# A change to a kernel

A Trainium2 kernel in raw Bass. Each change is traced through the code before it is run; then its result is given, and at the end why.

## The inputs

From the reference program:

~~~python
D_MODEL = 1024
BATCH = 1
SEQ = 128
DEPTH = 2
DEC_BATCH = 1
DEC_SEQ = 512
PAST_LEN = 128
GRID_W = 64
NORM_EPS = 1e-6
M_HEADS = 4
M_DH = 128
M_W = M_HEADS * M_DH
M_CHUNK = 64
G_HEADS = 4
G_DH = 128
G_W = G_HEADS * G_DH
G_CHUNK = 64
CONV_K = 5
A_HEADS = 8
A_KV = 2
A_DH = 64
A_GROUP = A_HEADS // A_KV
A_QW = A_HEADS * A_DH
A_KW = A_KV * A_DH
WINDOW = 128
A_BLOCK = 128
W_LEN = A_BLOCK + 2 * WINDOW
A_SCALE = A_DH ** -0.5
ROPE_BASE = 10000.0
P_HEADS = 8
P_NKEYS = 128
P_EXPERTS = P_NKEYS * P_NKEYS
P_DQ = 256
P_TOPK = 16
P_TOKBLOCK = 128
IN_SPLITS = (M_W, M_W, M_W, 2 * M_HEADS, 2 * M_HEADS, M_W,
             3 * G_W, 2 * G_HEADS, 2 * G_HEADS, G_W,
             A_QW, A_KW, A_KW, 3 * D_MODEL)
N_IN = sum(IN_SPLITS)
kernel_name = "hybrid_mlstm_gdn_swa_peer_diffusion_step"
F32 = jnp.float32
~~~

The reference program's inputs, by name, type and shape:

~~~text
x_prompt: float32 [1, 128, 1024]
x_sample: float32 [1, 512, 1024]
state_mlstm_C: float32 [1, 2, 2, 4, 128, 128]
state_mlstm_n: float32 [1, 2, 2, 4, 128]
state_mlstm_m: float32 [1, 2, 2, 4]
state_gdn_S: float32 [1, 2, 2, 4, 128, 128]
cache_attn_k: float32 [1, 2, 128, 2, 64]
cache_attn_v: float32 [1, 2, 128, 2, 64]
c: float32 [1, 1024]
c_ctx: float32 [1024]
ada_w: float32 [2, 1024, 6144]
ada_b: float32 [2, 6144]
norm1_g: float32 [2, 1024]
norm2_g: float32 [2, 1024]
w_in: float32 [2, 1024, 7968]
m_ig_b: float32 [2, 2, 4]
m_fg_b: float32 [2, 2, 4]
m_norm_g: float32 [2, 512]
g_conv_w: float32 [2, 5, 1536]
g_A_log: float32 [2, 2, 4]
g_dt_bias: float32 [2, 2, 4]
g_norm_g: float32 [2, 128]
a_qnorm_g: float32 [2, 64]
a_knorm_g: float32 [2, 64]
a_sink: float32 [2, 8]
w_br_m: float32 [2, 512, 1024]
w_br_g: float32 [2, 512, 1024]
w_br_a: float32 [2, 512, 1024]
w_out: float32 [2, 1024, 1024]
p_wq: float32 [2, 1024, 2048]
p_keys: float32 [2, 8, 2, 128, 128]
p_u: float32 [2, 16384, 1024]
p_v: float32 [2, 16384, 1024]
~~~

## The kernel

This version passes the check below. Parts that the changes do not touch are left out, as marked.

~~~python
import itertools
import math
import numpy as np
import concourse.bass as bass
from concourse import mybir
from contextlib import ExitStack, contextmanager
P = 128
DM = 1024
KD = DM // P
DEPTH = 2
NT = 5
TOK = NT * P
NH = 4
DH = 128
EPS = 1e-6
O_MQ, O_MK, O_MV, O_MI, O_MO = 0, 512, 1024, 1536, 1552
O_GQKV, O_GA, O_GZ = 2064, 3600, 3616
O_AQ, O_GATE = 4128, 4896
N_IN = 7968
AH, AKV, ADH = 8, 2, 64
A_SCALE = ADH ** -0.5
PH, PK, PTOP = 8, 128, 16
# ... lines 23 to 28 left out
COFF = {}
_o = 0
for _n, _w in _LAYOUT:
    COFF[_n] = (_o, _w)
    _o += _w
NCONST = _o
# ... lines 35 to 69 left out
    before = np.where(col >= row, 0.0, -BIG)
    after = np.where(col <= row, 0.0, -BIG)
# ... lines 72 to 76 left out
def program(nc, A, outs, scratch):
# ... lines 78 to 83 left out
    AX = mybir.AxisListType
    mm = nc.tensor.matmul
    tr = nc.tensor.transpose
    ds = bass.ds
    V, S, G = nc.vector, nc.scalar, nc.gpsimd
# ... lines 89 to 93 left out
    with top:
        def sb(scope, name, shape, dt=f32):
            return scope.enter_context(nc.sbuf_tensor(name, shape, dt))
        def sem(name):
            s = stage_scope[-1].enter_context(nc.semaphore(name))
            stage_sems.append(s)
            return s
# ... lines 101 to 109 left out
                    def _(pool):
                        pool.dma_reset()
                        for s in stage_sems:
                            pool.sem_clear(s)
                stage_scope.pop()
        pb = [top.enter_context(nc.psum_tensor(f"pb{i}", [P, 512], f32)) for i in range(8)]
        x = sb(top, "x", [P, NT, DM])
        ident = sb(top, "identity", [P, P])[:, :]
# ... lines 118 to 124 left out
        v4 = lambda a: a.rearrange("p (h s) -> p h s", h=4)
# ... lines 126 to 128 left out
        def chain(name, eng):
            if name not in chain_sem:
                chain_sem[name], chain_at[name] = sem(f"{name}_chain"), 0
            def link(ins):
                chain_at[name] += 1
                ins.then_inc(chain_sem[name], 1)
                eng.wait_ge(chain_sem[name], chain_at[name])
            return link
# ... lines 137 to 144 left out
                def _(sp):
                    sp.dma_start(ident[:, :], A["consts"][:, COFF["ident"][0]:COFF["ident"][0] + P]).then_inc(s_con, 16)
                    sp.dma_start(x[:, 0, :], A["x_prompt"][0, :, :]).then_inc(s_x, 16)
                    sp.dma_start(x[:, 1:NT, :], A["x_sample"][0, :, :].rearrange("(t p) d -> p t d", p=P)).then_inc(s_x, 16)
                    sp.wait_ge(s_con, 16)
                    sp.wait_ge(s_x, 32)
                @block.vector
                def _(dve):
                    V.memset(lbase[:, :], 0.0).then_inc(s_lb, 1)
                    dve.wait_ge(s_lb, 1)
                @block.scalar
                def _(act):
                    act.dma_start(condT[:, :, 0], A["c_ctx"].rearrange("(k p) -> p k", p=P), allow_slow_non_contiguous=True).then_inc(s_cd, 16)
                    act.dma_start(condT[:, :, 1], A["c"][0, :].rearrange("(k p) -> p k", p=P), allow_slow_non_contiguous=True).then_inc(s_cd, 16)
                    act.wait_ge(s_cd, 32)
                    S.activation(condT[:, :, :], condT[:, :, :], ACT.Silu).then_inc(s_sil, 1)
        hT = hS = con = ones = lev = levT = sel = yT = alpha = betar = cols = decbc = None
        def layer(l):
# ... lines 163 to 165 left out
            with ExitStack() as mix:
# ... lines 167 to 171 left out
                yT = {}
# ... lines 173 to 180 left out
                g_O = sb(mix, "g_O", [P, NT, 512])
# ... lines 182 to 196 left out
        def stage_modulation(l):
            ada_in = [sem(f"ada_in{k}") for k in range(KD)]
            ada_b_in, ada_done, mod_done, mod_out, s_sq, s_ms, s_rt, s_rs = [sem("ada_" + n) for n in (
                "bias_in", "product", "mod_done", "mod_out", "squared", "mean_square", "root", "rstd")]
            NCH = 4
            with ExitStack() as st:
# ... lines 203 to 207 left out
                rows = lambda n: slice(32 * n, 32 * n + 2)
                with nc.Block() as block:
                    @block.sync
                    def _(sp):
                        for k in range(KD):
                            sp.dma_start(W[:, k, :], A["ada_w"][l, k * P:(k + 1) * P, 0:NCH * 512]).then_inc(ada_in[k], 16)
                        for n in range(NCH):
                            sp.wait_ge(mod_done, n + 1)
                            sp.dma_start(modd[:, n * 512:(n + 1) * 512], mod[rows(n), :]).then_inc(mod_out, 16)
                        sp.wait_ge(mod_out, 16 * NCH)
                    @block.gpsimd
                    def _(pool):
                        for n in range(NCH):
                            pool.dma_start(bias[rows(n), :], A["ada_b"][l, None, n * 512:(n + 1) * 512].to_broadcast([2, 512])).then_inc(ada_b_in, 16)
                            if n >= 2:
                                pool.dma_start(gains[rows(n), :], A["norm1_g"][l, None, (n - 2) * 512:(n - 1) * 512].to_broadcast([2, 512])).then_inc(ada_b_in, 16)
                        pool.wait_ge(ada_b_in, 16 * (NCH + 2))
                    @block.tensor
                    def _(pe):
                        for k in range(KD):
                            pe.wait_ge(ada_in[k], 16)
                            for n in range(NCH):
                                last = mm(pb[n][rows(n), :], condT[:, k, :], W[:, k, n * 512:(n + 1) * 512], start=(k == 0), stop=(k == KD - 1))
                                if k == KD - 1:
                                    last.then_inc(ada_done, 1)
                    @block.scalar
                    def _(act):
                        for t in range(NT):
                            if t >= 2:
                                act.wait_ge(s_sq, t - 1)
                            S.activation(junk[:, t % 2, :], x[:, t, :], ACT.Square, accum_out=stats[:, 0, t:t + 1]).then_inc(s_sq, 1)
                        act.wait_ge(s_ms, 1)
                        S.activation(stats[:, 1, 0:NT], stats[:, 2, 0:NT], ACT.Sqrt).then_inc(s_rt, 1)
# ... lines 241 to 256 left out
        def norm_first(l, h, AB, proj_sems, chunks, Wb, Ws, ahead):
            s_in, s_mul, s_h, s_tr, s_evA, s_evV, con_in = [sem("nrm_" + n) for n in ("in", "mul", "h", "tr", "evA", "evV", "con_in")]
            w_in, w_hi, w_lo = proj_sems[0], proj_sems[1], proj_sems[2]
# ... lines 260 to 273 left out
                def _(pool):
                    ahead["gpsimd"](pool)
                    pool.wait_ge(w_hi, 1)
                    G.tensor_tensor(Ws[0][1][:, :, :], Wb[0][:, :, :], Ws[0][0][:, :, :], ALU.subtract).then_inc(w_lo, 1)
                @block.scalar
                def _(act):
                    act.wait_ge(w_in[0], 16)
                    S.activation(Ws[0][0][:, :, :], Wb[0][:, :, :], ACT.Copy).then_inc(w_hi, 1)
                    for t in range(NT):
                        for j in range(2):
                            act.wait_ge(s_tr, 2 * t + j + 1)
                            S.activation(hS[0][:, 4 * j:4 * j + 4, t * P:(t + 1) * P], v4(pb[2 * (t % 2) + j][:, :]), ACT.Copy).then_inc(s_evA, 1)
# ... lines 286 to 310 left out
        def gate_rows(l, scope, rowbuf):
# ... lines 312 to 341 left out
            def sync_after(sp):
                sp.wait_ge(r_mm, 4)
                for d, (r, e) in enumerate(((0, P - 1), (64, 0))):
                    sp.dma_start(new_m[0, l, d, :].rearrange("(h o) -> h o", o=1), m_[r:r + 4, e:e + 1]).then_inc(r_mout, 16)
                sp.wait_ge(r_mout, 32)
            def gpsimd(pool):
# ... lines 348 to 356 left out
                for q in range(4):
                    d, isg = q // 2, q % 2
                    for j in range(2):
# ... lines 360 to 362 left out
                        G.tensor_copy(w1[j][:, :, 32 * q:32 * q + 4], soft).then_inc(r_wc, 1)
                        G.tensor_copy(w2[j][:, :, 32 * q:32 * q + 4], other).then_inc(r_wc, 1)
            def tensor_at(pe, i):
# ... lines 366 to 376 left out
                if 16 <= i < 16 + NT:
                    t = i - 16
                    if t >= 2:
                        pe.wait_ge(r_col, t - 1)
# ... lines 381 to 387 stand in the diff
                elif i == 4:
                    act.wait_ge(r_absz, 1)
                    S.activation(e_, e_, ACT.Exp, scale=-1.0).then_inc(r_exp, 1)
# ... lines 391 to 459 left out
        CW = 256
        def weight_buffers(scope, name, n_raw=3):
            return ([sb(scope, f"{name}_W{i}", [P, KD, CW]) for i in range(n_raw)],
                    [[sb(scope, f"{name}_W{part}{i}", [P, KD, CW], f32r) for part in ("hi", "lo")] for i in range(2)])
# ... lines 464 to 467 left out
        def project(name, chunks, jobs, beside=None, nb=8, begun=None):
            beside = beside or {}
            in_, hi, lo, done, evA, evV, first_hi, first_lo, first_in = begun or project_sems(name)
# ... lines 471 to 474 left out
            def run(l, Wb, Ws):
                n_raw = len(Wb)
                with nc.Block() as block:
# ... lines 478 to 497 left out
                    def _(pool):
                        if "gpsimd" in beside:
                            beside["gpsimd"](pool)
                        for n in range(1, len(chunks)):
                            W, (Wh, Wl) = Wb[n % n_raw], Ws[n % 2]
                            pool.wait_ge(hi, n + 1 - base)
                            G.tensor_tensor(Wl[:, :, :], W[:, :, :], Wh[:, :, :], ALU.subtract).then_inc(lo, 1)
# ... lines 505 to 507 left out
                    def _(pe):
                        if "tensor" in beside:
                            beside["tensor"](pe)
                        for i, (n, kind, c, tokens, pieces, func) in enumerate(jobs):
# ... lines 512 to 515 left out
                            if i >= nb:
                                pe.wait_ge(evA if on_act[i - nb] else evV,
                                           act_before[i - nb + 1] if on_act[i - nb] else i - nb + 1 - act_before[i - nb + 1])
                            ready = (lambda k: pe.wait_ge(first_lo, k // 4 + 1) if k % 4 == 0 else None) if i == 0 and base else None
                            if kind == "rows":
                                last = product(pb[i % nb][:, 0:CW], lambda a, k: hS[a][:, k, c * P:(c + 1) * P], lambda a, k: Ws[n % 2][a][:, k, :], KD, ready)
                            else:
# ... lines 523 to 528 stand in the diff
                            act.wait_ge(in_[n % n_raw], 16 * (n // n_raw + 1 - (base if n % n_raw == 0 else 0)))
                            if n >= 2:
                                act.wait_ge(done, last_job[n - 2] + 1)
                            S.activation(Ws[n % 2][0][:, :, :], Wb[n % n_raw][:, :, :], ACT.Copy).then_inc(hi, 1)
                        if not begun:
                            for j in range(2):
                                act.wait_ge(first_in[j], 16)
                                ks = slice(4 * j, 4 * j + 4)
                                S.activation(Ws[0][0][:, ks, :], Wb[0][:, ks, :], ACT.Copy).then_inc(first_hi, 1)
                        if "scalar_first" in beside:
                            beside["scalar_first"](act)
                        for i, (n, kind, c, tokens, pieces, func) in enumerate(jobs):
                            if n + 1 < len(chunks) and (i == 0 or jobs[i - 1][0] != n):
                                weights_hi(n + 1)
                            if on_act[i]:
                                act.wait_ge(done, i + 1)
                                for out, a, b in pieces:
                                    src = pb[i % nb][:, a:b] if len(out.shape) == 2 else pb[i % nb][:, a:b].rearrange("p (h s) -> p h s", s=P)
# ... lines 547 to 553 stand in the diff
                            for j in range(2):
                                dve.wait_ge(first_hi, j + 1)
                                ks = slice(4 * j, 4 * j + 4)
                                V.tensor_tensor(Ws[0][1][:, ks, :], Wb[0][:, ks, :], Ws[0][0][:, ks, :], ALU.subtract).then_inc(first_lo, 1)
                        if "vector" in beside:
                            beside["vector"](dve, evA)
                        for i, (n, kind, c, tokens, pieces, func) in enumerate(jobs):
# ... lines 561 to 568 left out
        def stage_mlstm(l):
            ada_in = [sem(f"ada_in{b}") for b in range(4)]
            ada_b_in, ada_done, ada_sum, ada_gain, ada_out = [sem("ada_" + n) for n in ("bias_in", "product", "bias_added", "gained", "out")]
            (m_st_in, m_zero, m_kt, m_ktev, m_D, m_KQ, m_dm, m_E, m_S, m_inter, m_is, m_intra, m_num, m_kw, m_upd, m_C, m_out, m_O) = [
                sem("m_" + n) for n in ("state_in", "zeroed", "k_transposed", "k_tokens", "D", "KQ", "masked", "E", "S", "inter",
                                        "inter_scaled", "intra", "num", "k_weighted", "update", "C", "state_out", "O")]
            with ExitStack() as st:
                qk = sb(st, "m_qk", [P, 8, TOK])
                qT, kT = qk[:, 0:4, :], qk[:, 4:8, :]
# ... lines 578 to 589 left out
                with ExitStack() as wst:
                    ahead, beside = gate_rows(l, wst, rowbuf)
# ... lines 592 to 597 left out
                O = sb(st, "m_O", [P, NT, 512])
# ... lines 599 to 797 left out
        def finish_mixer(which, l, O, gate, gain, width):
            s_in, s_gg, s_sq, s_ms, s_rt, s_y, s_tr, s_ev = [sem(f"fin_{n}") for n in (
                "gain_in", "gate_gained", "squared", "mean_square", "root", "gated", "transposed", "evac")]
            with ExitStack() as st:
                sq = sb(st, f"fin_sq{which}", [P, NT * 4, DH])
                g = sb(st, f"fin_g{which}", [P, width])
                ms = sb(st, f"fin_ms{which}", [P, NT * 4])
                Oh = O[:, :, :].rearrange("p t (h e) -> p (t h) e", h=4)
                with nc.Block() as block:
                    @block.sync
                    def _(sp):
                        sp.dma_start(g[:, :], gain[l, None, :].to_broadcast([P, width])).then_inc(s_in, 16)
                    @block.scalar
                    def _(act):
                        for t in range(NT):
                            S.activation(sq[:, 4 * t:4 * t + 4, :], Oh[:, 4 * t:4 * t + 4, :], ACT.Square).then_inc(s_sq, 1)
                        act.wait_ge(s_ms, 1)
                        S.activation(ms[:, :], ms[:, :], ACT.Sqrt).then_inc(s_rt, 1)
                        for t in range(NT):
                            act.wait_ge(s_tr, t + 1)
                            S.activation(yT[which][:, :, t * P:(t + 1) * P], v4(pb[t % 2][:, :]), ACT.Copy).then_inc(s_ev, 1)
                    @block.vector
                    def _(dve):
# ... lines 821 to 825 left out
                        V.tensor_scalar(ms[:, :], ms[:, :], 1.0 / DH, EPS, ALU.mult, ALU.add).then_inc(s_ms, 1)
                        dve.wait_ge(s_rt, 1)
                        link(V.reciprocal(ms[:, :], ms[:, :]))
                        for t in range(NT):
                            dve.wait_ge(s_gg, t + 1)
                            for h in range(4):
                                hs = slice(h * DH, (h + 1) * DH)
                                last = V.scalar_tensor_tensor(out=O[:, t, hs], in0=O[:, t, hs], scalar=ms[:, 4 * t + h:4 * t + h + 1], in1=gate[:, t, hs],
                                                              op0=ALU.mult, op1=ALU.mult)
                            last.then_inc(s_y, 1)
                    @block.gpsimd
                    def _(pool):
                        pool.wait_ge(s_in, 16)
                        for t in range(NT):
                            gt_ = gate[:, t, :]
                            if width == DH:
                                G.tensor_tensor(v4(gt_), v4(gt_), g[:, None, :].to_broadcast([P, 4, DH]), ALU.mult).then_inc(s_gg, 1)
                            else:
                                G.tensor_tensor(gt_, gt_, g[:, :], ALU.mult).then_inc(s_gg, 1)
                    @block.tensor
                    def _(pe):
                        for t in range(NT):
                            pe.wait_ge(s_y, t + 1)
                            if t >= 2:
                                pe.wait_ge(s_ev, t - 1)
# ... lines 851 to 908 stand in the diff
            (a_small, a_ctx, a_sq, a_ms, a_rt, a_nrm, a_rp, a_kv, a_dup, a_trq, a_evq, a_trk, a_evk, a_sc, a_msk, a_nm, a_df, a_ex, a_es, a_pt,
             a_pe, a_pv, a_o, a_ot, a_oe) = [sem("a_" + n) for n in (
# ... lines 911 to 974 stand in the diff
                            V.tensor_tensor(X[:, AH:, :], X[:, AH:, :], gk[:, None, :].to_broadcast([P, AKV, ADH]), ALU.mult).then_inc(a_nrm, 1)
                            dve.wait_ge(a_nrm, t + 1)
                            if t > 0:
                                X4 = X.rearrange("p h (f j e) -> p h f j e", f=2, j=2)
                                Y4 = sq[:, t % 2, :].rearrange("p (h f j e) -> p h f j e", h=NQK, f=2, j=2)
                                sn = rot[:, 1, t - 1, :].rearrange("p (f j e) -> p f j e", f=2, j=2)
                                for j in range(2):
                                    link(V.tensor_tensor(Y4[:, :, :, j, :], X4[:, :, :, 1 - j, :],
# ... lines 983 to 995 stand in the diff
                                pool.wait_ge(a_rp, t)
                            src = (kc[:, 0, :] if t == NT else a[:, t, QW:QW + KVW]).rearrange("p (g e) -> p g e", g=AKV)
# ... lines 998 to 1018 stand in the diff
                    Oa = sb(sc_, "a_O", [P, 2, 512])
                    mx = sb(sc_, "a_mx", [P, 2, 4, AH])
                    lo = (0, 1, 1, 2, 3)
                    hi = (0, 2, 3, 4, 4)
                    nloc = [(hi[t] - lo[t] + 1) * P for t in range(NT)]
# ... lines 1024 to 1029 stand in the diff
                                for h in range(AH):
                                    i = 8 * t + h
                                    if i >= 4:
                                        pe.wait_ge(a_msk, i - 3)
                                    r = slice(64 * (h % 2), 64 * (h % 2) + 64)
                                    q = qT[r, h // 2, t * P:(t + 1) * P]
                                    last = mm(pb[i % 4][:, 0:nloc[t]], q, kT[r, h // 4, lo[t] * P:(hi[t] + 1) * P], start=True, stop=True)
# ... lines 1037 to 1060 left out
                            for t in range(NT):
# ... lines 1062 to 1075 left out
                                pv(t, AH - 1)
                            o_transpose(NT - 1)
                        @block.vector
                        def _(dve):
                            link = chain("dve", dve)
                            def mask(t):
# ... lines 1082 to 1087 stand in the diff
                                    if t:
                                        V.scalar_tensor_tensor(out=sc[:, b, h, 0:nk[t]], in0=pb[i % 4][:, 0:nk[t]], scalar=A_SCALE,
                                                               in1=amask[:, mask_at[t]:mask_at[t] + nk[t]], op0=ALU.mult, op1=ALU.add).then_inc(a_msk, 1)
# ... lines 1091 to 1093 left out
                                link(V.tensor_reduce(mx[:, b, 0, :], sc[:, b, :, 0:nk[t]], AX.X, ALU.max))
                                link(V.tensor_tensor(mx[:, b, 0, :], mx[:, b, 0, :], sink[:, :], ALU.max))
                                V.tensor_tensor(mx[:, b, 1, :], sink[:, :], mx[:, b, 0, :], ALU.subtract).then_inc(a_df, 1)
                                dve.wait_ge(a_df, t + 1)
                                V.tensor_scalar(mx[:, b, 0, :], mx[:, b, 0, :], -1.0, None, ALU.mult).then_inc(a_nm, 1)
                            def o_evac(t):
                                dve.wait_ge(a_ot, t + 1)
                                V.tensor_copy(yT[2][:, :, t * P:(t + 1) * P], v4(pb[7][:, :])).then_inc(a_oe, 1)
                            mask(0)
                            for t in range(NT):
# ... lines 1104 to 1112 left out
                                V.tensor_tensor(Oa[:, b, :].rearrange("p (h e) -> p h e", h=AH), pb[6][:, :].rearrange("p (h e) -> p h e", h=AH),
                                                mx[:, b, 3, :, None].to_broadcast([P, AH, ADH]), ALU.mult).then_inc(a_o, 1)
# ... lines 1115 to 1135 left out
        def stage_deltanet(l, O):
# ... lines 1137 to 1145 left out
            with ExitStack() as st:
# ... lines 1147 to 1154 left out
                with ExitStack() as cst:
# ... lines 1156 to 1170 left out
                    def conv(dve, evac):
# ... lines 1172 to 1176 left out
                        for c in range(CH):
                            dve.wait_ge(evac, 2 * c + 2)
# ... lines 1179 to 1181 left out
                            link(V.tensor_scalar(y, qkv[:, c, 0:TCONV], cw[:, c, 0:1], None, ALU.mult))
                            for j in range(1, 4):
                                link(V.scalar_tensor_tensor(out=y, in0=qkv[:, c, j:j + TCONV], scalar=cw[:, c, j:j + 1], in1=y,
# ... lines 1185 to 1191 stand in the diff
                                act.wait_ge(g_cv, c + 1)
                                S.activation(qkv[:, c, 0:P], cv[:, c % 3, 0:P], ACT.Silu)
                                S.activation(qkv[:, c, P:TOK], cv[:, c % 3, P + 2:TCONV], ACT.Silu).then_inc(g_si, 1)
                    with ExitStack() as wst:
                        project("gproj", [(A["w_in"], O_GQKV + CW * n) for n in range(6)], jobs,
                                dict(sync=load_taps, gpsimd=clear_pads, tensor=transpose_taps, vector=conv, scalar=silu))(
# ... lines 1198 to 1200 left out
                with ExitStack() as cst:
                    sq = sb(cst, "g_sq", [P, 2, TOK])
                    root = sb(cst, "g_root", [8, TOK])
# ... lines 1204 to 1206 left out
                    with nc.Block() as block:
                        @block.gpsimd
                        def _(pool):
                            link = chain("pool", pool)
                            link(G.memset(coef[:, 0:1], 1.0))
                            link(G.memset(coef[:, 1:2], EPS))
                            link(G.memset(pick[:, :], 0.0))
                            G.memset(coef[0:4, 0:1], float(DH)).then_inc(g_eps, 1)
                            G.memset(coef[0:4, 1:2], DH * EPS).then_inc(g_eps, 1)
                            G.memset(pick[:, 7:8], 1.0).then_inc(g_eps, 1)
# ... lines 1217 to 1267 left out
                qT = lambda h, c: qkv[:, h, c * P:(c + 1) * P]
                kT = lambda h, c: qkv[:, 4 + h, c * P:(c + 1) * P]
# ... lines 1270 to 1272 left out
                with ExitStack() as sc:
                    buf = lambda n: [sb(sc, f"g_{n}{d}", [P, 512]) for d in both]
                    EX, AM, AtW, Tv, Tt, QE, kb, vb, kd, it = [buf(n) for n in ("EX", "AM", "AtW", "Tv", "Tt", "QE", "kb", "vb", "kd", "it")]
# ... lines 1276 to 1283 left out
                        def _(sp):
                            for d in both:
                                sp.dma_start(v4(St[1][d][:, :]), A["state_gdn_S"][0, l, d, :, :, :].rearrange("h d e -> d h e")).then_inc(g_st_in, 16)
                            sp.wait_ge(g_S, 2)
                            for d in both:
                                sp.dma_start(new_S[0, l, d, :, :, :].rearrange("h d e -> d h e"), v4(St[0][d][:, :])).then_inc(g_out, 16)
                            sp.wait_ge(g_out, 32)
# ... lines 1291 to 1834 left out
                        def q_evac(i):
                            act.wait_ge(x_q, i + 1)
                            if i >= 1:
                                act.wait_ge(x_s, i)
                            S.activation(qT[:, :, :], pb[4 + i % 2][:, 0:2 * P].rearrange("p (c s) -> p c s", c=2), ACT.Copy).then_inc(x_qe, 1)
# ... lines 1840 to 1955 left out
                kT = sb(st, "kT", [P, 2 * PH, PK])
# ... lines 1957 to 1963 left out
                def _(sp):
                    sp.dma_start(y_prompt[0, :, :], x[:, 0, :]).then_inc(y_out, 16)
                    sp.dma_start(y_sample[0, :, :].rearrange("(t p) d -> p t d", p=P), x[:, 1:NT, :]).then_inc(y_out, 16)
                    sp.wait_ge(y_out, 32)
# ... lines 1968 to 1977 left out
def kernel(**inputs):
# ... lines 1979 to 1982 left out
    for name in _INS:
        a = np.ascontiguousarray(inputs[name])
        arrays[f"in_{name}"] = a
        args[name] = nc.dram_tensor(f"in_{name}", a.shape, mybir.dt.from_np(a.dtype), kind="ExternalInput").ap()
    arrays["in_consts"] = constants()
    args["consts"] = nc.dram_tensor("in_consts", (P, NCONST), mybir.dt.float32, kind="ExternalInput").ap()
# ... lines 1989 to 1994 left out
~~~

## The check

Each version is built for the chip and then run in the instruction-level simulator with its race detector on. The run must end, and the outputs must be finite and agree with the reference within bounds. A version can fail by a data race, a semaphore race, a deadlock, NaN or inf, wrong values, a read of memory that it has not written, or a refusal by the build. The simulator fills memory that was never written with NaN and refuses most reads of bytes that still belong to an earlier tile.

## Change 1, to the kernel above

~~~diff
--- before.py
+++ after.py
@@ -381,7 +381,7 @@
                     for j, a in enumerate((AI, WK, EM, SG)):
                         last = tr(pb[5 + t % 2][:, j * P:(j + 1) * P], a[:, t * P:(t + 1) * P], ident)
                     last.then_inc(r_tr, 1)
-            def scalar(act, i):
+            def scalar(act, i, evA):
                 if i == 0:
                     act.wait_ge(r_small, 16 * 10)
                     S.activation(sc2[:, 1:2], small[:, 2:3], ACT.Exp).then_inc(r_ea, 1)
@@ -523,6 +523,8 @@
                                 o, w = tokens
                                 last = product(pb[i % nb][:, 0:w], lambda a, k: Ws[n % 2][a][:, k, c * P:(c + 1) * P], lambda a, k: hS[a][:, k, o:o + w], KD, ready)
                             last.then_inc(done, 1)
+                        if "tensor_end" in beside:
+                            beside["tensor_end"](pe)
                     @block.scalar
                     def _(act):
                         def weights_hi(n):
@@ -547,7 +549,9 @@
                                     last = S.activation(out, src, ACT.Copy, scale=func) if isinstance(func, float) else S.activation(out, src, func)
                                 last.then_inc(evA, 1)
                             if "scalar" in beside:
-                                beside["scalar"](act, i)
+                                beside["scalar"](act, i, evA)
+                        if "scalar_end" in beside:
+                            beside["scalar_end"](act)
                     @block.vector
                     def _(dve):
                         if not begun:
@@ -851,58 +855,6 @@
                             for h in range(4):
                                 last = tr(pb[t % 2][:, h * P:(h + 1) * P], O[:, t, h * P:(h + 1) * P], ident)
                             last.then_inc(s_tr, 1)
-        def finish_beside(l, scope, O, gate, evacuated):
-            s_in, s_gg, s_sq, s_ms, s_rt, s_y, s_tr, s_ev = [sem(f"fin_{n}") for n in (
-                "gain_in", "gate_gained", "squared", "mean_square", "root", "gated", "transposed", "evac")]
-            sq = sb(scope, "fin_sq1", [P, NT * 4, DH])
-            g = sb(scope, "fin_g1", [P, DH])
-            ms = sb(scope, "fin_ms1", [P, NT * 4])
-            Oh = O[:, :, :].rearrange("p t (h e) -> p (t h) e", h=4)
-            TR_AT, EV_AT = 16, 16
-            def sync(sp):
-                sp.dma_start(g[:, :], A["g_norm_g"][l, None, :].to_broadcast([P, DH])).then_inc(s_in, 16)
-            def scalar_first(act):
-                for t in range(NT):
-                    S.activation(sq[:, 4 * t:4 * t + 4, :], Oh[:, 4 * t:4 * t + 4, :], ACT.Square).then_inc(s_sq, 1)
-                act.wait_ge(s_ms, 1)
-                S.activation(ms[:, :], ms[:, :], ACT.Sqrt).then_inc(s_rt, 1)
-            def scalar(act, i):
-                if EV_AT <= i < EV_AT + NT:
-                    t = i - EV_AT
-                    act.wait_ge(s_tr, t + 1)
-                    S.activation(yT[1][:, :, t * P:(t + 1) * P], v4(pb[6 + t % 2][:, :]), ACT.Copy).then_inc(s_ev, 1)
-            def vector(dve, evA):
-                link = chain("dve", dve)
-                for t in range(NT):
-                    dve.wait_ge(s_sq, t + 1)
-                    last = V.tensor_reduce(ms[:, 4 * t:4 * t + 4], sq[:, 4 * t:4 * t + 4, :], AX.X, ALU.add)
-                link(last)
-                V.tensor_scalar(ms[:, :], ms[:, :], 1.0 / DH, EPS, ALU.mult, ALU.add).then_inc(s_ms, 1)
-                dve.wait_ge(s_rt, 1)
-                link(V.reciprocal(ms[:, :], ms[:, :]))
-                for t in range(NT):
-                    dve.wait_ge(s_gg, t + 1)
-                    for h in range(4):
-                        hs = slice(h * DH, (h + 1) * DH)
-                        last = V.scalar_tensor_tensor(out=O[:, t, hs], in0=O[:, t, hs], scalar=ms[:, 4 * t + h:4 * t + h + 1], in1=gate[:, t, hs],
-                                                      op0=ALU.mult, op1=ALU.mult)
-                    last.then_inc(s_y, 1)
-            def gpsimd_after(pool, n, evA):
-                if n == 2:
-                    pool.wait_ge(s_in, 16)
-                    for t in range(NT):
-                        pool.wait_ge(evA, evacuated(t))
-                        G.tensor_tensor(v4(gate[:, t, :]), v4(gate[:, t, :]), g[:, None, :].to_broadcast([P, 4, DH]), ALU.mult).then_inc(s_gg, 1)
-            def tensor_at(pe, i):
-                if TR_AT <= i < TR_AT + NT:
-                    t = i - TR_AT
-                    pe.wait_ge(s_y, t + 1)
-                    if t >= 2:
-                        pe.wait_ge(s_ev, t - 1)
-                    for h in range(4):
-                        last = tr(pb[6 + t % 2][:, h * P:(h + 1) * P], O[:, t, h * P:(h + 1) * P], ident)
-                    last.then_inc(s_tr, 1)
-            return dict(sync=sync, scalar_first=scalar_first, scalar=scalar, vector=vector, gpsimd_after=gpsimd_after, tensor_at=tensor_at)
         QW, KVW = AH * ADH, AKV * ADH
         NQK = AH + AKV
         def stage_attention(l, g_O):
@@ -911,64 +863,90 @@
                 "small_in", "ctx_in", "squared", "mean_square", "root", "normed", "rotated", "kv_out", "k_doubled", "q_transposed", "q_evac",
                 "k_transposed", "k_evac", "scores", "masked", "neg_max", "sink_diff", "exp", "exp_sink", "p_transposed", "p_evac", "pv", "o",
                 "o_transposed", "o_evac")]
+            s_in, s_gg, s_sq, s_ms, s_rt, s_y, s_tr, s_ev, a_mask_in = [sem(n) for n in (
+                "fin_gain_in", "fin_gate_gained", "fin_squared", "fin_mean_square", "fin_root", "fin_gated", "fin_transposed", "fin_evac", "a_mask_in")]
             with ExitStack() as st:
                 a = sb(st, "a_qkv", [P, NT, QW + 2 * KVW])
-                with ExitStack() as wst:
-                    gz = sb(wst, "g_z", [P, NT, 512])
-                    beside = finish_beside(l, wst, g_O, gz, lambda t: NT + t + 1)
-                    project("zaproj", [(A["w_in"], O_GZ + CW * n) for n in range(2)] + [(A["w_in"], O_AQ + CW * n) for n in range(3)],
-                            [(n, "rows", t, None, [(gz[:, t, CW * n:CW * n + CW], 0, CW)], ACT.Silu) for n in range(2) for t in range(NT)] +
-                            [(2 + n, "rows", t, None, [(a[:, t, CW * n:CW * n + CW], 0, CW)], 1.0) for n in range(3) for t in range(NT)], beside, 6)(
-                                l, *weight_buffers(wst, "a", 2))
-                rot = sb(st, "a_rot", [P, 2, 4, ADH])
-                amask = sb(st, "a_mask", [P, 512 + 384])
                 gq = sb(st, "a_gq", [P, ADH])
                 gk = sb(st, "a_gk", [P, ADH])
                 sink = sb(st, "a_sinks", [P, AH])
                 kc = sb(st, "a_kc", [P, 2, KVW])
-                sq = sb(st, "a_sq", [P, 2, NQK * ADH])
                 ms = sb(st, "a_ms", [P, NT, NQK])
-                kd = sb(st, "a_kd", [P, NT + 1, AKV, 2, ADH])
                 qT = sb(st, "a_qT", [P, AH // 2, TOK])
                 kT = sb(st, "a_kT", [P, AKV, TOK + P])
-                with nc.Block() as block:
-                    @block.sync
-                    def _(sp):
-                        sp.dma_start(gq[:, :], A["a_qnorm_g"][l, None, :].to_broadcast([P, ADH])).then_inc(a_small, 16)
-                        sp.dma_start(gk[:, :], A["a_knorm_g"][l, None, :].to_broadcast([P, ADH])).then_inc(a_small, 16)
-                        sp.dma_start(sink[:, :], A["a_sink"][l, None, :].to_broadcast([P, AH])).then_inc(a_small, 16)
+                yflat = yT[1][:, :, :].rearrange("p h s -> p (h s)")
+                sq = yflat[:, 0:2 * NQK * ADH].rearrange("p (b n) -> p b n", b=2)
+                rot = yflat[:, 2 * NQK * ADH:2 * NQK * ADH + 8 * ADH].rearrange("p (j t e) -> p j t e", j=2, t=4)
+                with ExitStack() as wst:
+                    kd = sb(wst, "a_kd", [P, NT + 1, AKV, 2, ADH])
+                    gz = sb(wst, "g_z", [P, NT, 512])
+                    fg = sb(wst, "fin_g1", [P, DH])
+                    fms = sb(wst, "fin_ms1", [P, NT * 4])
+                    fsq = qT[:, :, :].rearrange("p j s -> p (j s)").rearrange("p (h e) -> p h e", e=DH)
+                    Oh = g_O[:, :, :].rearrange("p t (h e) -> p (t h) e", h=4)
+                    Z_AT = 3 * NT
+                    ROOT_AT = Z_AT
+                    Z_BANK = (5, 1, 2, 3, 0)
+                    TURN_AT = (Z_AT + 4, Z_AT + 6, Z_AT + 7, Z_AT + 9)
+                    def gpsimd(pool):
+                        pool.dma_start(kc[:, 0, :], A["cache_attn_k"][0, l, :, :, :].rearrange("t h d -> t (h d)")).then_inc(a_ctx, 16)
+                        pool.dma_start(kc[:, 1, :], A["cache_attn_v"][0, l, :, :, :].rearrange("t h d -> t (h d)")).then_inc(a_ctx, 16)
+                        pool.dma_start(gq[:, :], A["a_qnorm_g"][l, None, :].to_broadcast([P, ADH])).then_inc(a_small, 16)
+                        pool.dma_start(gk[:, :], A["a_knorm_g"][l, None, :].to_broadcast([P, ADH])).then_inc(a_small, 16)
+                        pool.dma_start(sink[:, :], A["a_sink"][l, None, :].to_broadcast([P, AH])).then_inc(a_small, 16)
                         for j, n in enumerate(("cos", "sin")):
-                            sp.dma_start(rot[:, j, :, :].rearrange("p t e -> p (t e)"), A["consts"][:, COFF[n][0]:COFF[n][0] + 256]).then_inc(a_small, 16)
-                        sp.dma_start(amask[:, :], A["consts"][:, COFF["amask"][0]:COFF["amask"][0] + 896]).then_inc(a_small, 16)
-                        sp.dma_start(kc[:, 0, :], A["cache_attn_k"][0, l, :, :, :].rearrange("t h d -> t (h d)")).then_inc(a_ctx, 16)
-                        sp.dma_start(kc[:, 1, :], A["cache_attn_v"][0, l, :, :, :].rearrange("t h d -> t (h d)")).then_inc(a_ctx, 16)
+                            pool.dma_start(rot[:, j, :, :].rearrange("p t e -> p (t e)"), A["consts"][:, COFF[n][0]:COFF[n][0] + 256]).then_inc(a_small, 16)
+                        pool.dma_start(fg[:, :], A["g_norm_g"][l, None, :].to_broadcast([P, DH])).then_inc(s_in, 16)
+                    def sync_after(sp):
                         sp.wait_ge(a_nrm, 1)
                         sp.dma_start(new_k[0, l, :, :, :].rearrange("t h d -> t (h d)"), a[:, 0, QW:QW + KVW]).then_inc(a_kv, 16)
                         sp.dma_start(new_v[0, l, :, :, :].rearrange("t h d -> t (h d)"), a[:, 0, QW + KVW:]).then_inc(a_kv, 16)
                         sp.wait_ge(a_kv, 32)
-                    @block.scalar
-                    def _(act):
-                        for t in range(NT):
+                    def q_evac(act, t):
+                        act.wait_ge(a_trq, t + 1)
+                        S.activation(qT[:, :, t * P:(t + 1) * P], v4(pb[4 + t % 2][:, :]), ACT.Copy).then_inc(a_evq, 1)
+                    def scalar(act, i, evA):
+                        if i == 0:
+                            for t in range(NT):
+                                S.activation(fsq[:, 4 * t:4 * t + 4, :], Oh[:, 4 * t:4 * t + 4, :], ACT.Square).then_inc(s_sq, 1)
+                        if 2 * NT <= i < Z_AT:
+                            t = i - 2 * NT
+                            act.wait_ge(evA, i + 1)
                             if t >= 2:
                                 act.wait_ge(a_ms, t - 1)
                             S.activation(sq[:, t % 2, :], a[:, t, 0:NQK * ADH], ACT.Square).then_inc(a_sq, 1)
-                        act.wait_ge(a_ms, NT + 1)
-                        S.activation(ms[:, :, :], ms[:, :, :], ACT.Sqrt).then_inc(a_rt, 1)
+                        if i == ROOT_AT:
+                            act.wait_ge(s_ms, 1)
+                            S.activation(fms[:, :], fms[:, :], ACT.Sqrt).then_inc(s_rt, 1)
+                            act.wait_ge(a_ms, NT + 1)
+                            S.activation(ms[:, :, :], ms[:, :, :], ACT.Sqrt).then_inc(a_rt, 1)
+                        for t, at in enumerate(TURN_AT):
+                            if i == at:
+                                q_evac(act, t)
+                    def scalar_end(act):
+                        q_evac(act, NT - 1)
+                        act.wait_ge(a_rp, NT - 1)
                         for t in range(NT):
-                            act.wait_ge(a_trq, t + 1)
-                            S.activation(qT[:, :, t * P:(t + 1) * P], v4(pb[t % 2][:, :]), ACT.Copy).then_inc(a_evq, 1)
-                    @block.vector
-                    def _(dve):
+                            act.wait_ge(s_tr, t + 1)
+                            S.activation(yT[1][:, :, t * P:(t + 1) * P], v4(pb[Z_BANK[t]][:, :]), ACT.Copy).then_inc(s_ev, 1)
+                    def vector(dve, evA):
                         link = chain("dve", dve)
+                        for t in range(NT):
+                            dve.wait_ge(s_sq, t + 1)
+                            last = V.tensor_reduce(fms[:, 4 * t:4 * t + 4], fsq[:, 4 * t:4 * t + 4, :], AX.X, ALU.add)
+                        link(last)
+                        V.tensor_scalar(fms[:, :], fms[:, :], 1.0 / DH, EPS, ALU.mult, ALU.add).then_inc(s_ms, 1)
                         for t in range(NT):
                             dve.wait_ge(a_sq, t + 1)
                             V.tensor_reduce(ms[:, t, :], sq[:, t % 2, :].rearrange("p (h e) -> p h e", h=NQK), AX.X, ALU.add).then_inc(a_ms, 1)
                         dve.wait_ge(a_ms, NT)
                         V.tensor_scalar(ms[:, :, :], ms[:, :, :], 1.0 / ADH, EPS, ALU.mult, ALU.add).then_inc(a_ms, 1)
+                        dve.wait_ge(s_rt, 1)
+                        V.reciprocal(fms[:, :], fms[:, :])
                         dve.wait_ge(a_rt, 1)
                         link(V.reciprocal(ms[:, :, :], ms[:, :, :]))
-                        dve.wait_ge(a_small, 96)
-                        for t in range(NT):
+                        dve.wait_ge(a_small, 80)
+                        def normed(t):
                             X = a[:, t, 0:NQK * ADH].rearrange("p (h e) -> p h e", h=NQK)
                             link(V.tensor_tensor(X, X, ms[:, t, :, None].to_broadcast([P, NQK, ADH]), ALU.mult))
                             V.tensor_tensor(X[:, 0:AH, :], X[:, 0:AH, :], gq[:, None, :].to_broadcast([P, AH, ADH]), ALU.mult)
@@ -983,13 +961,32 @@
                                                          sn[:, None, :, j, :].to_broadcast([P, NQK, 2, 16]), ALU.mult))
                                 link(V.tensor_tensor(X, X, rot[:, 0, t - 1, None, :].to_broadcast([P, NQK, ADH]), ALU.mult))
                                 V.tensor_tensor(a[:, t, 0:NQK * ADH], a[:, t, 0:NQK * ADH], sq[:, t % 2, :], ALU.add).then_inc(a_rp, 1)
-                        for t in range(NT + 1):
-                            dve.wait_ge(a_trk, t + 1)
-                            V.tensor_copy(kT[:, :, t * P:(t + 1) * P], pb[2 + t % 2][:, 0:2 * P].rearrange("p (g s) -> p g s", g=AKV)).then_inc(a_evk, 1)
-                    @block.gpsimd
-                    def _(pool):
-                        pool.wait_ge(a_ctx, 32)
-                        for t in [NT] + list(range(NT)):
+                        def k_evac(n):
+                            t = NT if n == 0 else n - 1
+                            dve.wait_ge(a_trk, n + 1)
+                            V.tensor_copy(kT[:, :, t * P:(t + 1) * P], pb[6 + n % 2][:, 0:2 * P].rearrange("p (g s) -> p g s", g=AKV)).then_inc(a_evk, 1)
+                        def gated(t):
+                            dve.wait_ge(s_gg, t + 1)
+                            for h in range(4):
+                                hs = slice(h * DH, (h + 1) * DH)
+                                last = V.scalar_tensor_tensor(out=g_O[:, t, hs], in0=g_O[:, t, hs], scalar=fms[:, 4 * t + h:4 * t + h + 1], in1=gz[:, t, hs],
+                                                              op0=ALU.mult, op1=ALU.mult)
+                            last.then_inc(s_y, 1)
+                        normed(0)
+                        normed(1)
+                        normed(2)
+                        k_evac(0)
+                        k_evac(1)
+                        normed(3)
+                        k_evac(2)
+                        normed(4)
+                        k_evac(3)
+                        for t in range(NT):
+                            gated(t)
+                        k_evac(4)
+                        k_evac(5)
+                    def gpsimd_after(pool, n, evA):
+                        def doubled(t):
                             if t == 0:
                                 pool.wait_ge(a_nrm, 1)
                             elif t < NT:
@@ -998,21 +995,63 @@
                             for j in range(2):
                                 last = G.tensor_copy(kd[:, t, :, j, :], src)
                             last.then_inc(a_dup, 1)
-                    @block.tensor
-                    def _(pe):
-                        for t in range(NT + 1):
-                            pe.wait_ge(a_dup, NT + 1 if t == NT else t + 2)
-                            if t < NT:
-                                if t >= 2:
-                                    pe.wait_ge(a_evq, t - 1)
-                                for j in range(4):
-                                    last = tr(pb[t % 2][:, j * P:(j + 1) * P], a[:, t, j * P:(j + 1) * P], ident)
-                                last.then_inc(a_trq, 1)
-                            if t >= 2:
-                                pe.wait_ge(a_evk, t - 1)
-                            for g in range(AKV):
-                                last = tr(pb[2 + t % 2][:, g * P:(g + 1) * P], kd[:, t, g, :, :].rearrange("p j e -> p (j e)"), ident)
-                            last.then_inc(a_trk, 1)
+                        def gained(t):
+                            pool.wait_ge(evA, Z_AT + NT + t + 1)
+                            G.tensor_tensor(v4(gz[:, t, :]), v4(gz[:, t, :]), fg[:, None, :].to_broadcast([P, 4, DH]), ALU.mult).then_inc(s_gg, 1)
+                        if n == 4:
+                            pool.wait_ge(a_ctx, 32)
+                            pool.wait_ge(s_in, 16)
+                            doubled(NT)
+                            doubled(0)
+                            doubled(1)
+                            doubled(2)
+                            gained(0)
+                            doubled(3)
+                            gained(1)
+                            gained(2)
+                            doubled(4)
+                            gained(3)
+                            gained(4)
+                    def k_turn(pe, n):
+                        t = NT if n == 0 else n - 1
+                        pe.wait_ge(a_dup, n + 1)
+                        if n >= 2:
+                            pe.wait_ge(a_evk, n - 1)
+                        for g in range(AKV):
+                            last = tr(pb[6 + n % 2][:, g * P:(g + 1) * P], kd[:, t, g, :, :].rearrange("p j e -> p (j e)"), ident)
+                        last.then_inc(a_trk, 1)
+                    def q_turn(pe, t):
+                        pe.wait_ge(a_rp if t else a_nrm, t if t else 1)
+                        if t >= 2:
+                            pe.wait_ge(a_evq, t - 1)
+                        for j in range(4):
+                            last = tr(pb[4 + t % 2][:, j * P:(j + 1) * P], a[:, t, j * P:(j + 1) * P], ident)
+                        last.then_inc(a_trq, 1)
+                    def tensor_at(pe, i):
+                        for t, at in enumerate(TURN_AT):
+                            if i == at:
+                                q_turn(pe, t)
+                                if t == 0:
+                                    k_turn(pe, 0)
+                                k_turn(pe, t + 1)
+                    def tensor_end(pe):
+                        q_turn(pe, NT - 1)
+                        k_turn(pe, NT)
+                        for t in range(NT):
+                            pe.wait_ge(s_y, t + 1)
+                            if t == 0:
+                                pe.wait_ge(a_evq, NT - 1)
+                            for h in range(4):
+                                last = tr(pb[Z_BANK[t]][:, h * P:(h + 1) * P], g_O[:, t, h * P:(h + 1) * P], ident)
+                            last.then_inc(s_tr, 1)
+                    beside = dict(gpsimd=gpsimd, sync_after=sync_after, scalar=scalar, scalar_end=scalar_end, vector=vector, gpsimd_after=gpsimd_after,
+                                  tensor_at=tensor_at, tensor_end=tensor_end)
+                    columns = (2, 0, 1)
+                    project("zaproj", [(A["w_in"], O_AQ + CW * n) for n in columns] + [(A["w_in"], O_GZ + CW * n) for n in range(2)],
+                            [(j, "rows", t, None, [(a[:, t, CW * n:CW * n + CW], 0, CW)], 1.0) for j, n in enumerate(columns) for t in range(NT)] +
+                            [(3 + n, "rows", t, None, [(gz[:, t, CW * n:CW * n + CW], 0, CW)], ACT.Silu) for n in range(2) for t in range(NT)], beside, 4)(
+                                l, *weight_buffers(wst, "a", 2))
+                amask = sb(st, "a_mask", [P, 512 + 384])
                 with ExitStack() as sc_:
                     sc = sb(sc_, "a_sc", [P, 2, AH, 512])
                     pT = sb(sc_, "a_pT", [P, 2, 512])
@@ -1024,6 +1063,10 @@
                     nk = [nloc[t] + (P if t else 0) for t in range(NT)]
                     mask_at = (None, P, 0, 0, 512)
                     with nc.Block() as block:
+                        @block.sync
+                        def _(sp):
+                            sp.dma_start(amask[:, :], A["consts"][:, COFF["amask"][0]:COFF["amask"][0] + 896]).then_inc(a_mask_in, 16)
+                            sp.wait_ge(a_mask_in, 16)
                         @block.tensor
                         def _(pe):
                             def scores(t):
@@ -1082,6 +1125,8 @@
                                 b = t % 2
                                 if t >= 2:
                                     dve.wait_ge(a_pt, 8 * (t - 1))
+                                if t == 1:
+                                    dve.wait_ge(a_mask_in, 16)
                                 for h in range(AH):
                                     i = 8 * t + h
                                     dve.wait_ge(a_sc, i + 1)
@@ -1185,7 +1230,7 @@
                                                             op0=ALU.mult, op1=ALU.add))
                             V.scalar_tensor_tensor(out=y, in0=qkv[:, c, 4:4 + TCONV], scalar=cw[:, c, 4:5], in1=y,
                                                    op0=ALU.mult, op1=ALU.add).then_inc(g_cv, 1)
-                    def silu(act, job):
+                    def silu(act, job, evA):
                         last_job = job == 2 * CH - 1
                         if job % 2 and job >= 5:
                             for c in range(job // 2 - 2, CH if last_job else job // 2 - 1):
~~~

### Trace

1. The diff in order.
- `gate_rows.scalar` gains `evA`.
- `project`: hooks `tensor_end` and `scalar_end`; `scalar` is called with `evA`.
- `finish_beside` is removed, with its buffers and its use of banks 6 and 7.
- `stage_attention`: nine semaphores; `sq` and `rot` become views of `yT[1]`, `fsq` a view of `qT`; `kd` moves into `wst`; the q/k norm, rotation, doubling and transposes move beside the projection. It now has 25 jobs with `nb` 4, on banks 0-3; turns use banks 4-7 and `Z_BANK = (5, 1, 2, 3, 0)`.
- `amask` is allocated and loaded in the scores block, with `a_mask_in`.
- `silu` gains `evA`.

2. Signatures. The three printed `scalar` hooks (`gate_rows`, `silu`, attention) all take `evA`. Whether an unprinted caller passes two arguments cannot be seen. `tensor_end` and `scalar_end` are guarded by `in beside`.

3. View sizes. `yT[1]` holds 4*640 = 2560 floats per partition, inferred from the write `yT[1][:, :, t * P:(t + 1) * P]` of a `v4` bank. `sq` takes 0:1280 and `rot` 1280:1792, so they fit and are disjoint. `fsq` is 4*640 = 2560 floats = 20 by 128, matching `NT * 4` heads. The allocation line of `yT` is left out, so its dtype cannot be read.

4. Job map. Jobs 0-4 write columns 512:768 of `a`, 5-9 columns 0:256, 10-14 columns 256:512; 15-19 and 20-24 write the halves of `gz`. Does `act.wait_ge(evA, i + 1)` count correctly? It needs every job to be evacuated by ScalarE. The definition of `on_act` is left out, but the ACT branch handles both a float and a function, and the removed `NT + t + 1` counted Silu jobs alike. On that reading, after job i `evA` is i+1. At i = 10+t all of `a[:, t, 0:640]` is written; the square of tile t then reads it. Tiles 2, 3, 4 wait `a_ms` 1, 2, 3, releasing the `sq` slot.

5. The g_O statistics. ScalarE squares into `fsq` at i = 0; VectorE waits `s_sq` 1..5, reduces, links, and raises `s_ms`. It then waits `a_sq` 1..5; `a_ms` climbs to 5 and to 6 after the scale. ScalarE at i = 15 waits `s_ms` 1 and `a_ms` 6, raising `s_rt` and `a_rt`. `V.reciprocal(fms[:, :], fms[:, :])` has no increment: could `gated` read stale `fms`? The Trainium skill warns that a VectorE drain alone does not make a same-engine read safe, and gives a semaphore or one intervening instruction as a remedy. Here the following reciprocal is linked and waited on; the VectorE queue is strict FIFO and five linked `normed` calls follow before `gated(0)`.

6. DMA loads. `a_small` receives gq, gk, sink, cos, sin: 5*16 = 80, and VectorE waits 80, the full total. `a_ctx` is 32 and `s_in` 16, both awaited by Pool at `n == 4`. `chunks` has five entries, so n reaches 4; the call of `gpsimd_after` stands in left-out lines, and the removed hook with the same three arguments shows it exists. Issuing from GpSimd is permitted for plain loads.

7. First turns, for deadlock. Pool's n = 4 needs `weights_hi(4)`, issued by ScalarE at i = 15 before that job's evacuation, after `done` 15. Pool then performs doubled NT, 0, 1, 2 (`a_nrm` 1, `a_rp` 1, 2), so `a_dup` is 4. VectorE runs `normed` 0, 1, 2 without needing PE. PE at i = 19 (the hook stands before the product, since none follows it in the printed tail): `q_turn(0)` needs `a_nrm` 1, `k_turn(0)` and `k_turn(1)` need `a_dup` 1 and 2. All these are independent of job 19.

8. Middle turns. Pool `gained(0)` waits `evA` 21, job 20, which PE reaches after i = 19. VectorE `k_evac(0)`, `k_evac(1)` use `a_trk` 1, 2, then `normed(3)`. PE i = 21: `a_rp` 1, `a_dup` 3, `a_evk` 1. PE i = 22: `a_rp` 2, `a_evq` 1 (ScalarE at i = 19), `a_dup` 4, `a_evk` 2. `k_evac(2)` needs `a_trk` 3, from i = 21; then `normed(4)`. PE i = 24: `a_rp` 3, `a_evq` 2 (ScalarE at i = 21), `a_evk` 3, and `a_dup` 5, from `doubled(3)` after `gained(0)`. No demand points at job 24 itself.

9. Last turns. `gained(1)`, `gained(2)` need `evA` 22, 23, then `doubled(4)` with `a_rp` 4. `tensor_end`: `q_turn(4)` needs `a_rp` 4 and `a_evq` 3 (i = 22); `k_turn(5)` needs `a_dup` 6 and `a_evk` 4, where `k_evac(3)` needs `a_trk` 4 from i = 22. `gained(3)`, `gained(4)` need `evA` 24, 25. VectorE's `gated` calls follow `k_evac(3)`, while `k_evac(4)` and `k_evac(5)` come after them; no PE line needs `a_evk` above 4. ScalarE's `q_evac(3)` and `q_evac(4)` get `a_trq` 4 and 5 before any `s_tr`. The graph is acyclic.

10. PSUM banks. Could the final g_O transposes overwrite an unread bank? Bank 5 last held `q_turn(3)`; `pe.wait_ge(a_evq, NT - 1)` is 4, its evacuation. Bank 1 last held job 21: `s_y` 2 follows `s_gg` 2, which follows `evA` 22. Banks 2, 3, 0 held jobs 22, 23, 24, released through `evA` 23, 24, 25. The k banks 6 and 7 and q banks 4 and 5 each wait for the evacuation two turns earlier. The tile order in `Z_BANK` is what makes the dropped `s_ev` wait unnecessary.

11. Overlaid SBUF. `scalar_end` writes `yT[1]` over `sq` and `rot`: `act.wait_ge(a_rp, NT - 1)` is 4, and `a_rp` rises once each for tiles 1-4, the last rotation read included. `qT` over `fsq`: `q_evac(0)` waits `a_trq` 1, from `a_nrm` 1, raised after all VectorE reductions. `g_O` is rewritten by `gated` only after `s_sq` 5. `kd` and `gz` have their writers before readers through `a_dup` and `s_gg`.

12. Outputs and order. `kT` places n = 0 at tile NT and n at n-1, matching Pool's order NT, 0..4. `sync_after` reads `a[:, 0, 512:768]` after `a_nrm` 1, following its evacuation and norm. `columns` maps weight and destination with the same n.

13. `amask`. `mask(0)` does not read it (`if t:`); `mask(1)` waits `a_mask_in` 16 before its loop, and later masks follow on that queue. Whether this block had another sync body is not visible in the gaps.

14. Space and operands. The stage's projection buffers rise from 85,584 to 99,640 bytes per partition; the base is partly left out, so no total can be formed. GpSimd operands are all in SBUF, PSUM writes are fp32 transposes, and each VectorE instruction has at most one PSUM input, all starting at partition 0.

15. No printed line yields a fault. The riskiest access is PE writing `Z_BANK` without an evacuation wait, closed by `pool.wait_ge(evA, Z_AT + NT + t + 1)` through `s_gg` and `s_y`. What remains is unseen: SBUF room and the dtype of `yT`. The forecast is a pass.

Verdict before the run: it passes the check (chance of passing: 78 in 100).

### Result

The version passed the check. It also gave the right result on a Trainium2 chip.

## Why change 1 passed

A near version failed with a data race:

~~~text
PsumBankConflict: PSUM bank conflict (core 0): DVE READ(pb6) and the earlier PE WRITE(pb6) both use PSUM bank 6, partitions 0-31, and nothing orders them: the earlier instruction is PE instruction #3685 and engine DVE is only synchronized with PE instructions through #3683.
Prior Instruction I-7262 :  PE Matmult out=[dt.float32@pb6_set+384:[[512, 128], [1, 128]]] in=[dt.float32@identity_set:[[128, 128], [1, 128]], dt.float32@a_kd_set+128:[[1536, 128], [1, 128]]] start_tensor_calc=True stop_tensor_calc=True is_transpose=True tile_size=(128, 128) tile_position=(0, 0)  update:S[a_k_transposed]++1
[cut]
~~~

From that version to this one (the hunks that bear on the fault; 3 others are left out):

~~~diff
--- before.py
+++ after.py
@@ -964,5 +965,5 @@
                             t = NT if n == 0 else n - 1
                             dve.wait_ge(a_trk, n + 1)
-                            V.tensor_copy(kT[:, :, t * P:(t + 1) * P], pb[6][:, 2 * P * (n % 2):2 * P * (n % 2) + 2 * P].rearrange("p (g s) -> p g s", g=AKV)).then_inc(a_evk, 1)
+                            V.tensor_copy(kT[:, :, t * P:(t + 1) * P], pb[6 + n % 2][:, 0:2 * P].rearrange("p (g s) -> p g s", g=AKV)).then_inc(a_evk, 1)
                         def gated(t):
                             dve.wait_ge(s_gg, t + 1)
@@ -1018,5 +1019,5 @@
                             pe.wait_ge(a_evk, n - 1)
                         for g in range(AKV):
-                            last = tr(pb[6][:, (2 * (n % 2) + g) * P:(2 * (n % 2) + g + 1) * P], kd[:, t, g, :, :].rearrange("p j e -> p (j e)"), ident)
+                            last = tr(pb[6 + n % 2][:, g * P:(g + 1) * P], kd[:, t, g, :, :].rearrange("p j e -> p (j e)"), ident)
                         last.then_inc(a_trk, 1)
                     def q_turn(pe, t):
~~~

The tightest place is the pair of K turns that PE issues back to back at i = 19: `k_turn(pe, 0)`, then `k_turn(pe, t + 1)` with t = 0. The second needs only `a_dup` 2, since `if n >= 2:` skips the evacuation wait, so its writes can run while VectorE copies turn 0 out.

In this version `pb[6 + n % 2]` puts turn 0 in bank 6 and turn 1 in bank 7. Turn 2 returns to bank 6 only after `pe.wait_ge(a_evk, n - 1)`, which is 1.

The near version kept both turns in `pb[6]`, in separate column halves. Its message names a PE write to `pb6_set+384` from `a_kd_set+128`: n = 1, g = 1, tile 0. DVE is synchronized through #3683 and that write is #3685. Two transposes make a turn, so the read is likely `k_evac(0)`, which waits for `a_trk` 1; the message does not print that instruction.

The deciding rule is in the message (same bank, partitions 0-31, nothing orders them) and in the Trainium skill's PSUM page: engines collide by bank and quadrant, even at disjoint columns.

The trace in hindsight. The forecast was right. Step 10 decided it: K turns alternate banks 6 and 7 and wait for the evacuation two turns earlier. It did not single out the adjacent turns 0 and 1, where the bank split alone protects.

Step 15 is false in "PE writing `Z_BANK` without an evacuation wait": tile 0 uses bank 5 behind `pe.wait_ge(a_evq, NT - 1)`, which is 4. The quoted `evA` line gives 22 to 25 for tiles 1-4, in banks 1, 2, 3 and 0, and covers only those banks; its 21 for tile 0 says nothing of bank 5. Step 10's last sentence is also wrong about the cause: the old `s_ev` wait guarded the reuse of two banks, and it can go because the five tiles now use five different banks; the order in `Z_BANK` is what lets the `evA` counts stand in for waits on the projection's evacuations.

Steps 2, 4, 6 and 7 rested partly on left-out lines (other `scalar` callers, `on_act`, the `gpsimd_after` call, the place of the `tensor_at` hook), and step 3 on the unseen `yT` allocation. The pass settles the doubts about SBUF room and the `yT` dtype.

To carry over. When transposes are double-buffered in PSUM and a second engine evacuates them, check that two turns in flight with no wait between them use different banks or quadrants, not just different columns of one bank; a wait for the evacuation two turns earlier does not order adjacent turns.
